# Two layers of attention, convolution and pooling branches with gated feed-forward

A Trainium2 kernel in raw Bass, and a series of changes to it. Each change is traced through the code, then its result is given.

For each of two layers the sync engine streams 136 weight units through the four slots of `raw`. ScalarE writes a rounded high part of each unit into `w_hi`, and VectorE, or GpSimd for a few units, subtracts it from `raw` to give `w_lo`; TensorE then adds three products of high and low parts in PSUM. Unit U_MT is the exception: its matmuls read `raw` itself, so only two of its columns are split, to keep the counts going. TensorE accumulates in the banks of `acc`, transposes through `tp` and uses `misc` for small products, while ScalarE and VectorE empty them. Counting semaphores order the engines: `raw_in`, `hi_done`, `lo_done`, `pool_lo` and `unit_used` for the weights, and pairs of full and free counts for the PSUM banks.

## The inputs

The reference program's inputs, by name, type and shape:

~~~text
x: float32 [1, 256, 1024]
positions: int32 [1, 256]
mix_norm_pre: float32 [2, 1024]
w_in: float32 [2, 1024, 5280]
q_norm: float32 [2, 384]
w_uq: float32 [2, 384, 768]
kv_norm: float32 [2, 256]
w_uk: float32 [2, 256, 512]
w_uv: float32 [2, 256, 512]
w_attn_o: float32 [2, 512, 1024]
conv_w: float32 [2, 31, 512]
conv_b: float32 [2, 512]
conv_ln_g: float32 [2, 512]
conv_ln_b: float32 [2, 512]
w_conv_o: float32 [2, 512, 1024]
pool_w: float32 [2, 4, 128, 128]
pool_scale: float32 [2, 512]
w_pool_o: float32 [2, 512, 1024]
w_mix_o: float32 [2, 1024, 1024]
mix_norm_post: float32 [2, 1024]
ffn_norm_pre: float32 [2, 1024]
w_gate: float32 [2, 1024, 2816]
w_up: float32 [2, 1024, 2816]
w_down: float32 [2, 2816, 1024]
ffn_norm_post: float32 [2, 1024]
~~~

## The kernel

This version passes the check below. Parts that the changes do not touch are left out, as marked.

~~~python
from contextlib import ExitStack
import concourse.bass as bass
import numpy as np
from concourse import mybir
F32 = mybir.dt.float32
F32R = mybir.dt.float32r
I32 = mybir.dt.int32
ALU = mybir.AluOpType
ACT = mybir.ActivationFunctionType
AX_X = mybir.AxisListType.X
P = 128
LAYERS, SEQ, D = 2, 256, 1024
TOK = SEQ // P
KD = D // P
HEADS, NOPE, ROPE, VDIM = 8, 64, 32, 64
QK = NOPE + ROPE
HR = ROPE // 2
Q_RANK, KV_RANK = 384, 256
CONV, TAPS = 512, 31
CT = CONV // P
POOL_WINDOWS = (2, 4, 8, 16)
D_FF = 2816
FT = D_FF // P
EPS = 1e-6
MASKED = -2.0 ** 127
TWO_PI = 6.283185307179586
PI_BELOW = 3.1415925
ROUND = 12582912.0
TURN = (6.28125, 0.0019350051879882812, 3.01991598196e-07)
WU = 1024
RING = 4
(U_G, U_A, U_CQ, U_CKV, U_Q, U_POOL, U_K, U_V, U_MT, U_GATE, U_POOLO, U_ATTNO, U_CONVO, U_MIX, U_FFN,
 U_LAST, U_DOWN, UNITS) = (0, 4, 8, 12, 16, 19, 23, 24, 25, 26, 50, 54, 58, 62, 70, 110, 114, 136)
CKV_W = KV_RANK + ROPE
FULL_CHUNKS = 5
LAST_W = D_FF - 512 * FULL_CHUNKS
POOL_LO = {(l, u) for l in range(LAYERS) for u in (U_FFN, U_FFN + 1, U_FFN + 3)}
POOL_LO |= {(0, 1), (0, 3)} | {(l, u) for l in range(1, LAYERS) for u in (0, 1, 3)}
def on_pool(g):
    return (g // UNITS, g % UNITS) in POOL_LO
def lo_count(g):
    return sum(on_pool(i) == on_pool(g) for i in range(g + 1))
PAIR = (("G", "CQ", "Q", "K", "GATE0", "GATE2", "GATE4", "POOLO", "ATTNO", "CONVO", "MIX",
# ... lines 44 to 46 left out
WIDE = ("MIX", "DOWN")
LAST_UNIT = (
# ... lines 49 to 52 left out
FULL = (len(PAIR[0]), len(PAIR[1]) - len(WIDE))
FREED = len(PAIR[0]) - len(WIDE)
def freed(pair, use):
    before = PAIR[pair][:PAIR[pair].index(use)]
    return len([u for u in before if u not in WIDE])
def fulls(pair, use):
    upto = PAIR[pair][:PAIR[pair].index(use) + 1]
    return len([u for u in upto if pair == 0 or u not in WIDE])
TP = (["X0", "X1", "X2", "X3", "HC0", "HC1", "CQ0", "CQ1", "CKV0", "CKV1", "Q0", "Q1", "Q2", "Q3", "MT0", "MT1",
       "K0", "K1", "K2", "K3", "P0", "P1", "P2", "P3", "O0", "P4", "P5", "P6", "P7", "O1",
       "M0", "M1", "M2", "M3", "F0", "F1", "F2", "F3"] + [f"H{i}" for i in range(10)] + ["HL0", "HL1"])
TPN = {name: n for n, name in enumerate(TP)}
T_USES = len(TP)
HI_OF = [n for n in TP if n[:2] != "HC" and n[0] not in "PQK"]
MUL_OF = [n for n in TP if n[0] in "XF"]
def tp_fulls(n):
    return len([i for i in range(n % 2, n + 1, 2) if TP[i] != "MT1"])
TP_FULL = (tp_fulls(T_USES - 2), tp_fulls(T_USES - 1))
M_Q, M_D, M_S, M_STAT = 0, 1, 2, 6
M_USES = 7
R_X, R_CQ, R_CKV, R_MIX, R_F, R_DOWN, NSTAT = 0, 2, 4, 6, 8, 10, 12
STAT_WIDTH = [D, D, Q_RANK, Q_RANK, KV_RANK, KV_RANK, D, D, D, D, D, D]
C_PRE, C_PREF, C_QN, C_KVN, C_PS, C_CB, C_LG, C_LB, C_CW, NPAR = 0, 8, 16, 19, 21, 25, 29, 33, 37, 161
K_ID, K_FREQ, K_ONE, K_MASK, K_BAND, NCONST = 0, 128, 144, 272, 400, 1936
BANDW = SEQ + P
H_CQ, H_CKV, H_O, H_POOL, H_CONV = 0, 3, 5, 9, 13
STEPS = HEADS // 2 * TOK
TAP_ORDER = [(c, k) for k in range(TAPS) for c in range(CT)]
GATES = 24
def after_gate(i):
    half = i // 2
    if i % 2 == 0:
        return (half - 1 if 0 <= half - 1 < STEPS else None, half - 2 if 0 <= half - 2 < STEPS else None, None)
    return None, None, half - 2 if 0 <= half - 2 < STEPS else None
O_AFTER = (12, 20)
def unit_scales(u):
    if U_Q <= u < U_POOL:
        return [(0, HEADS * QK, C_QN + u - U_Q)]
    if u in (U_K, U_V):
        return [(0, 512, C_KVN), (512, WU, C_KVN + 1)]
    if U_POOLO <= u < U_ATTNO:
        i = (u - U_POOLO) % 2
        return [(0, 512, C_PS + 2 * i), (512, WU, C_PS + 2 * i + 1)]
    return None
def build(nc, W, par_d, const_d, gain_d, x_d, pos_d, out_d):
    with ExitStack() as ctx:
        def sb(name, shape, dt=F32):
            return ctx.enter_context(nc.sbuf_tensor(name, shape, dt))
        def sem(name):
            return ctx.enter_context(nc.semaphore(name))
# ... lines 103 to 159 left out
        acc = ctx.enter_context(nc.psum_tensor("acc", [P, 4, 512], F32))
        tp = ctx.enter_context(nc.psum_tensor("tp", [P, 2, 512], F32))
        misc = ctx.enter_context(nc.psum_tensor("misc", [P, 2, 512], F32))
        raw_in = [sem(f"raw_in{s}") for s in range(RING)]
        hi_done = sem("hi_done")
        lo_done = sem("lo_done")
        pool_lo = sem("pool_lo")
        unit_used = sem("unit_used")
        full = [sem(f"full{b}") for b in range(2)]
        free = [sem(f"free{b}") for b in range(4)]
        tp_full = [sem(f"tp_full{b}") for b in range(2)]
        tp_free = [sem(f"tp_free{b}") for b in range(2)]
        tp_hi = sem("tp_hi")
        mul_done = sem("mul_done")
        misc_full = [sem(f"misc_full{b}") for b in range(2)]
        misc_free = [sem(f"misc_free{b}") for b in range(2)]
        const_in = sem("const_in")
        late_in = sem("late_in")
        x_in = [sem(f"x_in{t}") for t in range(TOK)]
        setup = sem("setup")
        ang_ready = sem("ang_ready")
        tables = sem("tables")
        half_set = sem("half_set")
        rhalf_done = sem("rhalf_done")
        mask_in = sem("mask_in")
        x_ready = [sem(f"x_ready{t}") for t in range(TOK)]
        ssq_done = sem("ssq_done")
        r_done = sem("r_done")
        mean_done = sem("mean_done")
        gain_in = sem("gain_in")
        yg_done = sem("yg_done")
        pad_zero = sem("pad_zero")
# ... lines 192 to 216 left out
        def tokens(t):
            return slice(t * P, (t + 1) * P)
        def split3(ap, a):
            return ap.rearrange("p (a b) -> p a b", a=a)
        def f(ap):
            return ap.bitcast(F32)
        def lo_ready(eng, g):
            eng.wait_ge(pool_lo if on_pool(g) else lo_done, lo_count(g))
        def acc_full(eng, l, b, use):
            pair, t = b // 2, b % 2
            if use in WIDE:
                pair, t = 0, b // 2
            if t == 0:
                eng.wait_ge(full[pair], l * FULL[pair] + fulls(pair, use))
            else:
                eng.wait_ge(unit_used, l * UNITS + LAST_UNIT[pair][use] + 1)
        def acc_freed(eng, l, b, use):
            eng.wait_ge(free[b], l * FREED + freed(b // 2, use) + 1)
        def tp_filled(eng, l, n):
            if TP[n] == "MT1":
                eng.wait_ge(unit_used, l * UNITS + U_MT + 1)
            else:
                eng.wait_ge(tp_full[n % 2], l * TP_FULL[n % 2] + tp_fulls(n))
        def tp_emptied(eng, l, n):
            eng.wait_ge(tp_free[n % 2], l * (T_USES // 2) + n // 2 + 1)
        def hi_stored(eng, l, n):
            eng.wait_ge(tp_hi, l * len(HI_OF) + HI_OF.index(TP[n]) + 1)
        def misc_emptied(eng, l, b, use):
            eng.wait_ge(misc_free[b], l * M_USES + use + 1)
        def stat_ready(eng, l, n):
            eng.wait_ge(r_done, l * NSTAT + n + 1)
        def rstd(l, n):
            return rstd_all[:, l * NSTAT + n:l * NSTAT + n + 1]
        @block.sync
        def _(sp):
            sp.dma_start(x[:, 0, :], x_d[0:P, :]).then_inc(x_in[0], 16)
            sp.dma_start(const[:, 0:K_ONE], const_d[:, 0:K_ONE]).then_inc(const_in, 16)
            sp.dma_start(par[:, :, :], par_d).then_inc(const_in, 16)
            sp.dma_start(pos_i[:, :], pos_d).then_inc(const_in, 16)
            def load(l, u, width):
                g = l * UNITS + u
                if g >= RING:
                    if (g - RING) % UNITS == U_MT:
                        sp.wait_ge(unit_used, g - RING + 1)
                    else:
                        lo_ready(sp, g - RING)
                sp.dma_start(raw[:, g % RING, 0:width], W[g * P:(g + 1) * P, 0:width]
                             ).then_inc(raw_in[g % RING], 16)
            def load_gain(l, n):
                if l or n:
                    sp.wait_ge(yg_done, l * 8 + n * 4)
                sp.dma_start(gain[:, :], gain_d[l * 2 + n:l * 2 + n + 1, :].to_broadcast((P, D))
                             ).then_inc(gain_in, 16)
            for l in range(LAYERS):
                for u in range(UNITS):
                    load(l, u, unit_width(u))
                    if u == U_CQ:
                        load_gain(l, 0)
                    if u == U_FFN + 12:
                        load_gain(l, 1)
            for t in range(TOK):
                for h in range(2):
                    sp.wait_ge(x_ready[t], 4 * (LAYERS - 1) + 3 + h)
                    k = slice(512 * h, 512 * (h + 1))
                    sp.dma_start(out_d[t * P:(t + 1) * P, k], x[:, t, k]).then_inc(stored, 16)
            sp.wait_ge(stored, 16 * 2 * TOK)
        @block.tensor
        def _(pe):
            def mm3(out, a_hi, a_lo, b_hi, b_lo, start, stop):
                pe.matmul(out, a_hi, b_hi, start=start, stop=False)
                pe.matmul(out, a_hi, b_lo, start=False, stop=False)
                return pe.matmul(out, a_lo, b_hi, start=False, stop=stop)
            XT, HT = (xT_hi, xT_lo), (hT_hi, hT_lo)
            def tok_mm(g, t, kts, width, banks, srcT, first, last):
                s_hi, s_lo = srcT
                s = g % RING
                for i, kt in enumerate(kts):
                    for j, b in enumerate(banks):
                        c = (i * len(banks) + j) * width
                        mm = mm3(b, s_hi[:, kt, tokens(t)], s_lo[:, kt, tokens(t)],
                                 w_hi[:, s, c:c + width], w_lo[:, s, c:c + width], kt == first, kt == last)
                return mm
            pe.wait_ge(const_in, 48)
            for l in range(LAYERS):
                base = l * UNITS
                def unit_ready(u):
                    lo_ready(pe, base + u)
                def bank_free(b, use):
                    pair = b // 2
                    i = PAIR[pair].index(use)
                    last = PAIR[pair][i - 1] if i else "DOWN" if l else None
                    if last in WIDE:
                        pe.wait_ge(x_ready[b // 2], (l if i else l - 1) * 4 + 2 * WIDE.index(last) + b % 2 + 1)
                    elif last:
                        pe.wait_ge(free[b], l * FREED + freed(pair, use))
                def tp_wait(n):
                    if l * (T_USES // 2) + n // 2:
                        pe.wait_ge(tp_free[n % 2], l * (T_USES // 2) + n // 2)
                def misc_wait(b, use):
                    if l * M_USES + use:
                        pe.wait_ge(misc_free[b], l * M_USES + use)
                def col_group(u0, n, per, width, pair, use, srcT, kt0=0, beside=None, after=None, mid=None):
                    for i in range(n):
                        if beside:
                            beside(i)
                        unit_ready(u0 + i)
                        for t in range(TOK):
                            b = 2 * pair + t
                            if i == 0:
                                bank_free(b, use)
                            if t == 1 and i == n - 1 and mid:
                                mid()
                            kts = [kt0 + i * per + k for k in range(per)]
                            mm = tok_mm(base + u0 + i, t, kts, width, [acc[:, b, 0:width]], srcT,
                                        kt0, kt0 + n * per - 1)
                            if t == 1:
                                mm.then_inc(unit_used, 1)
                            elif i == n - 1:
                                mm.then_inc(full[pair], 1)
                        if after:
                            after(i)
                def transposes(n, blocks):
                    b = n % 2
                    tp_wait(n)
                    for i, (src, rows) in enumerate(blocks):
                        mm = pe.transpose(tp[0:rows, b, i * P:(i + 1) * P], src, ident)
                    mm.then_inc(tp_full[b], 1)
                def x_transposes(l, name, t):
                    for h in range(2):
                        if name == "X" and l == 0:
                            pe.wait_ge(x_in[t], 16)
                        else:
                            pe.wait_ge(x_ready[t], l * 4 + (h + 1 if name == "F" else h - 1))
                        n = l * T_USES + TPN[f"{name}{2 * t + h}"]
                        b = n % 2
# ... lines 352 to 357 left out
                def first_group(u0, name, use):
                    for t in range(TOK):
                        if t == 1:
                            x_transposes(l, name, 1)
                        bank_free(t, use)
                        for i in range(4):
                            if i % 2 == 0:
                                tp_emptied(pe, l, TPN[f"{name}{2 * t + i // 2}"])
                            if t == 0:
                                unit_ready(u0 + i)
                            mm = tok_mm(base + u0 + i, t, [2 * i, 2 * i + 1], 512, [acc[:, t, :]], XT, 0, KD - 1)
                            if t == 1:
                                mm.then_inc(unit_used, 1)
                            elif i == 3:
                                mm.then_inc(full[0], 1)
                def wide_group(u0, n, use, srcT, waits, ahead=None):
                    def one(i, t):
# ... lines 375 to 379 left out
                        if t == 1:
                            mm.then_inc(unit_used, 1)
                        elif i == n - 1:
                            mm.then_inc(full[0], 1)
                    for first, last in [(0, 2)] + [(i, i + 1) for i in range(2, n - 4)] + [(n - 4, n)]:
                        for t in range(TOK):
                            for i in range(first, last):
                                if t == 0:
                                    waits(i)
                                    unit_ready(u0 + i)
                                elif i == n - 1 and ahead:
                                    ahead()
                                one(i, t)
                if l == 0:
                    x_transposes(0, "X", 0)
                first_group(U_G, "X", "G")
                col_group(U_A, 4, 2, 512, 1, "A", XT)
                def hc_transposes(i):
                    if i == 1:
                        for t in range(TOK):
                            acc_freed(pe, l, 2 + t, "A")
                            transposes(TPN["HC0"] + t, [(hc[:, t, c * P:(c + 1) * P], P) for c in range(CT)])
                col_group(U_CQ, 4, 2, Q_RANK, 0, "CQ", XT, beside=hc_transposes)
                def cq_transposes(i):
                    if i == 2:
                        for t in range(TOK):
                            acc_freed(pe, l, t, "CQ")
                            transposes(TPN["CQ0"] + t, [(cq[:, t, c * P:(c + 1) * P], P) for c in range(3)])
                col_group(U_CKV, 4, 2, CKV_W, 1, "CKV", XT, beside=cq_transposes)
                for i in range(3):
                    unit_ready(U_Q + i)
                    for t in range(TOK):
                        if i == 0:
                            tp_emptied(pe, l, TPN["CQ0"] + t)
# ... lines 414 to 416 left out
                        if t == 1:
                            mm.then_inc(unit_used, 1)
                        elif i == 2:
                            mm.then_inc(full[0], 1)
# ... lines 421 to 449 left out
                col_group(U_V, 1, 2, 512, 1, "V", HT, kt0=H_CKV)
                unit_ready(U_MT)
                for h in range(2):
                    misc_emptied(pe, l, h, M_D)
                    n = TPN["MT0"] + h
                    tp_wait(n)
                    for g in range(2 * h, 2 * h + 2):
                        s = (base + U_MT) % RING
                        mm = pe.matmul(tp[:, n % 2, (g % 2) * SEQ:(g % 2 + 1) * SEQ], raw[:, s, g * P:(g + 1) * P],
                                       pooled[:, g, :], start=True, stop=True)
                    mm.then_inc(tp_full[n % 2] if h == 0 else unit_used, 1)
                def k_transposes(n):
                    hh, t = n // 2, n % 2
# ... lines 463 to 484 left out
                def p_transposes(n):
                    t = n % 2
                    pe.wait_ge(exp_done, l * STEPS + (n + 1))
                    transposes(TPN[f"P{n}"], [(probs[:, n % 2, i, k * P:(k + 1) * P], P)
                                              for i in range(2) for k in range(t + 1)])
# ... lines 490 to 499 left out
                def o_transposes(half):
                    for t in range(TOK):
                        misc_emptied(pe, l, t, M_S + 2 * half + 1)
                    transposes(TPN[f"O{half}"], [(o_sb[:, t, c * P:(c + 1) * P], P)
                                                 for c in range(2 * half, 2 * half + 2) for t in range(TOK)])
# ... lines 505 to 520 left out
                def norm_mean():
                    pe.wait_ge(csum_done, l * 4 + 2)
                    misc_wait(0, M_STAT)
                    pe.matmul(misc[:, 0, 0:SEQ], ones, csum[:, 0, :], start=True, stop=True
                              ).then_inc(misc_full[0], 1)
# ... lines 526 to 532 left out
                def norm_spread():
                    pe.wait_ge(diag_done, l * TOK + TOK)
                    pe.matmul(misc[:, 1, 0:SEQ], ones, diag[:, :], start=True, stop=True
                              ).then_inc(spread, 1)
                def pool_beside(i):
                    if i == 0:
                        for h in range(2):
                            tp_emptied(pe, l, TPN["MT0"] + h)
                        norm_mean()
# ... lines 542 to 569 left out
                def hid_transposes(name, chunk, tiles):
                    for t in range(TOK):
                        acc_freed(pe, l, 2 + t, chunk)
                        transposes(TPN[name] + t, [(hid[:, t, c * P:(c + 1) * P], P) for c in range(tiles)])
# ... lines 574 to 580 left out
                def down_waits(i):
                    if i == 2:
                        hid_transposes("HL0", "FL", 2)
                    if i % 4 == 0:
                        for t in range(TOK):
                            tp_emptied(pe, l, TPN["H0"] + i // 2 + t)
                wide_group(U_DOWN, FT, "DOWN", HT, down_waits,
                           (lambda: x_transposes(l + 1, "X", 0)) if l + 1 < LAYERS else None)
        @block.scalar
        def _(act):
            act.dma_start(x[:, 1, :], x_d[P:2 * P, :]).then_inc(x_in[1], 16)
            act.preload_act_table(ACT.Sigmoid)
            for l in range(LAYERS):
                base = l * UNITS
                def hi(u):
                    g = base + u
                    s, width = g % RING, split_width(u)
                    act.wait_ge(raw_in[s], 16 * (g // RING + 1))
                    if g >= RING:
                        act.wait_ge(unit_used, g - RING + 1)
                    for first, end, col in unit_scales(u) or [(0, width, None)]:
                        by = 1.0 if col is None else par[:, l, col:col + 1]
                        ins = act.activation(w_hi[:, s, first:end], raw[:, s, first:end], ACT.Copy, scale=by)
                    ins.then_inc(hi_done, 1)
                def his(first, last):
                    for u in range(first, last):
                        hi(u)
                def bank(b, use):
                    acc_full(act, l, b, use)
                def stat(n):
                    stat_ready(act, l, n)
                    return rstd(l, n)
                def square(n, src, scale=1.0, at=None):
                    i = (l if at is None else at) * NSTAT + n
                    if i:
                        act.wait_ge(ssq_done, i)
# ... lines 617 to 623 left out
                def hi_T(name, dst, by=1.0):
                    n = TPN[name]
                    tp_filled(act, l, n)
                    w = dst.shape[1] * dst.shape[2]
                    act.activation(dst, split3(tp[0:dst.shape[0], n % 2, 0:w], dst.shape[1]), ACT.Copy, scale=by
                                   ).then_inc(tp_hi, 1)
                def wide_square(at, n, t, use):
                    acc_full(act, at, 2 * t, use)
                    square(n, acc[:, 2 * t:2 * t + 2, :].rearrange("p a n -> p (a n)"), at=at)
                def x_square(n, t, count):
                    act.wait_ge(x_ready[t], count)
                    square(n, x[:, t, :])
                def entry(u0, name, n, post, at, r_post, count):
                    if post:
                        wide_square(at, r_post, 0, post)
                    his(u0, u0 + (3 if post else 1))
                    for h in range(2):
                        hi_scaled(f"{name}{h}", xT_hi[:, 4 * h:4 * h + 4, tokens(0)])
                    if post:
                        wide_square(at, r_post + 1, 1, post)
                    his(u0 + (3 if post else 1), u0 + 4)
                    if post:
                        x_square(n, 0, count)
                    else:
                        act.wait_ge(x_in[0], 16)
                        square(n, x[:, 0, :])
                    for h in range(2):
                        hi_scaled(f"{name}{2 + h}", xT_hi[:, 4 * h:4 * h + 4, tokens(1)])
                    if post:
                        x_square(n + 1, 1, count)
                    else:
                        act.wait_ge(x_in[1], 16)
                        square(n + 1, x[:, 1, :])
                if l == 0:
                    entry(U_G, "X", R_X, None, 0, 0, 0)
                else:
                    entry(U_G, "X", R_X, "DOWN", l - 1, R_DOWN, l * 4)
                his(4, 6)
# ... lines 662 to 717 left out
                def store_T(name, dst):
                    n = TPN[name]
                    tp_filled(act, l, n)
                    act.activation(dst, split3(tp[0:QK, n % 2, :], 4), ACT.Copy).then_inc(tp_free[n % 2], 1)
                def store_q(hh):
                    for t in range(TOK):
                        store_T(f"Q{2 * hh + t}", q_t[hh][0:QK, :, tokens(t)])
# ... lines 725 to 739 left out
                for t in range(TOK):
                    bank(2 + t, "V")
                    act.activation(v_sb[:, t, :], acc[:, 2 + t, :], ACT.Copy,
                                   scale=rstd(l, R_CKV + t)).then_inc(free[2 + t], 1)
                his(29, 30)
                for h in range(2):
                    hi_T(f"MT{h}", hT_hi[:, H_POOL + 2 * h:H_POOL + 2 * h + 2, :])
# ... lines 747 to 751 left out
                def conv_square():
                    act.wait_ge(centred, l + 1)
                    act.activation(sq[:, :, :], xc, ACT.Square).then_inc(sq_done, 1)
                def conv_silu():
                    act.wait_ge(scaled_done, l + 1)
                    for c in range(CT):
                        act.activation(sq[:, c, :], xc[:, c, :], ACT.Silu, scale=par[:, l, C_LG + c:C_LG + c + 1],
                                       bias=par[:, l, C_LB + c:C_LB + c + 1]).then_inc(csilu, 1)
                    act.wait_ge(csilu, l * CT + CT)
                    act.activation(hT_hi[:, H_CONV:H_CONV + CT, :], sq[:, :, :], ACT.Copy).then_inc(conv_hi, 1)
                def store_p(m):
                    n = TPN[f"P{m}"]
                    tp_filled(act, l, n)
                    if m >= 2:
                        act.wait_ge(pv_done, l * STEPS + (m - 1))
                    blocks = 2 * (m % 2 + 1)
                    act.activation(pT[:, m % 2, 0:blocks, :], split3(tp[:, n % 2, 0:blocks * P], blocks),
                                   ACT.Copy).then_inc(tp_free[n % 2], 1)
                def exponentials(n):
                    keys = (n % 2 + 1) * P
                    act.wait_ge(max_done, l * STEPS + (n + 1))
                    for i in range(2):
                        e = act.activation(probs[:, n % 2, i, 0:keys], misc[:, n % 2, i * keys:(i + 1) * keys],
                                           ACT.Exp, bias=nmx[:, n % 2, i:i + 1],
                                           accum_out=rsum[:, n % 2, i:i + 1])
                    e.then_inc(exp_done, 1)
                for i in range(GATES):
# ... lines 779 to 786 left out
                            act.activation(gates[:, t, branch * D + 512 * h:branch * D + 512 * (h + 1)],
                                           acc[:, 2 * pair + t, :], ACT.Tanh,
                                           scale=rhalf[:, l * TOK + t:l * TOK + t + 1]
                                           ).then_inc(free[2 * pair + t], 1)
                    if i < 2:
                        for n in range(2 * i, 2 * i + 2):
                            store_T(f"K{n}", k_t[i][0:QK, :, tokens(n % 2)])
                    if i in O_AFTER:
                        half_ = O_AFTER.index(i)
                        hi_T(f"O{half_}", hT_hi[:, H_O + 2 * half_:H_O + 2 * half_ + 2, :])
                    s_n, p_n, _ = after_gate(i)
                    if p_n is not None:
                        store_p(p_n)
                    if s_n is not None:
                        exponentials(s_n)
                    if i == 18:
                        act.preload_act_table(ACT.Silu)
                conv_square()
                his(54, 57)
                conv_silu()
                his(57, 65)
                for t in range(TOK):
                    hi_T(f"M{t}", xT_hi[:, 0:4, tokens(t)], 0.5)
                his(65, 68)
                for t in range(TOK):
                    hi_T(f"M{2 + t}", xT_hi[:, 4:8, tokens(t)], 0.5)
                his(68, 70)
                entry(U_FFN, "F", R_F, "MIX", l, R_MIX, l * 4 + 2)
                his(74, 78)
                for t in range(TOK):
                    bank(t, "F0")
                    act.activation(sg[:, t, :], acc[:, t, :], ACT.Silu, scale=stat(R_F + t)
                                   ).then_inc(free[t], 1)
                his(78, 82)
                for j in range(1, FULL_CHUNKS):
                    his(U_FFN + 8 * j + 4, U_FFN + 8 * j + 8)
                    for t in range(TOK):
                        bank(t, f"F{j}")
                        acc_freed(act, l, 2 + t, f"F{j - 1}")
                        act.activation(sg[:, t, :], acc[:, t, :], ACT.Silu, scale=rstd(l, R_F + t)
                                       ).then_inc(free[t], 1)
                    for t in range(TOK):
                        hi_T(f"H{2 * (j - 1) + t}", hT_hi[:, 4 * (j - 1):4 * j, tokens(t)])
                    his(U_FFN + 8 * j + 8, U_FFN + 8 * j + 12)
                his(114, 116)
                for t in range(TOK):
                    bank(t, "FL")
                    acc_freed(act, l, 2 + t, "F4")
                    act.activation(sg[:, t, 0:LAST_W], acc[:, t, 0:LAST_W], ACT.Silu, scale=rstd(l, R_F + t)
                                   ).then_inc(free[t], 1)
                act.preload_act_table(ACT.Sigmoid)
                for t in range(TOK):
                    hi_T(f"H{8 + t}", hT_hi[:, FT - 6:FT - 2, tokens(t)])
                his(116, 120)
                for t in range(TOK):
                    hi_T(f"HL{t}", hT_hi[:, FT - 2:FT, tokens(t)])
                his(120, 136)
            for t in range(TOK):
                wide_square(LAYERS - 1, R_DOWN + t, t, "DOWN")
        @block.vector
        def _(dve):
# ... lines 848 to 855 left out
                    k = slice(512 * h, 512 * (h + 1))
                    dve.tensor_tensor(acc[:, 2 * t + h, :], acc[:, 2 * t + h, :], gain[:, k], ALU.mult
                                      ).then_inc(yg_done, 1)
                stat_ready(dve, l, n)
                for h in range(2):
                    k = slice(512 * h, 512 * (h + 1))
                    dve.wait_ge(yg_done, at + h + 1)
                    dve.scalar_tensor_tensor(out=x[:, t, k], in0=acc[:, 2 * t + h, :], scalar=rstd(l, n),
                                             in1=x[:, t, k], op0=ALU.mult, op1=ALU.add).then_inc(x_ready[t], 1)
            for l in range(LAYERS):
                base = l * UNITS
                def lo(u):
                    g = base + u
                    if on_pool(g):
                        return
                    s, width = g % RING, split_width(u)
                    dve.wait_ge(hi_done, g + 1)
                    for first, end, col in unit_scales(u) or []:
                        ins = dve.scalar_tensor_tensor(
                            out=w_lo[:, s, first:end], in0=raw[:, s, first:end], scalar=par[:, l, col:col + 1],
                            in1=f(w_hi[:, s, first:end]), op0=ALU.mult, op1=ALU.subtract)
                    if not unit_scales(u):
                        ins = dve.tensor_tensor(w_lo[:, s, 0:width], raw[:, s, 0:width], f(w_hi[:, s, 0:width]),
                                                ALU.subtract)
                    ins.then_inc(lo_done, 1)
                def los(first, last):
                    for u in range(first, last):
                        lo(u)
                def scaled(name, tiles, width, col):
                    n = TPN[name]
                    tp_filled(dve, l, n)
                    g = par[:, l, col:col + tiles].unsqueeze(2).to_broadcast((P, tiles, width))
                    v = split3(tp[:, n % 2, 0:tiles * width], tiles)
                    dve.tensor_tensor(v, v, g, ALU.mult).then_inc(mul_done, 1)
                def lo_T(name, dst, src_hi):
                    n = TPN[name]
                    hi_stored(dve, l, n)
                    a = dst.shape[1]
                    dve.tensor_tensor(dst, split3(tp[0:dst.shape[0], n % 2, 0:a * dst.shape[2]], a), f(src_hi),
                                      ALU.subtract).then_inc(tp_free[n % 2], 1)
                def x_parts(name, t, col, between=None):
                    for h in range(2):
                        scaled(f"{name}{2 * t + h}", 4, P, col + 4 * h)
                    if between is not None:
                        lo(between)
                    for h in range(2):
                        k = slice(4 * h, 4 * h + 4)
                        lo_T(f"{name}{2 * t + h}", xT_lo[:, k, tokens(t)], xT_hi[:, k, tokens(t)])
                def bank(b, use):
                    acc_full(dve, l, b, use)
# ... lines 906 to 921 left out
                tapped = [0]
                def taps(count):
                    for c, k in TAP_ORDER[tapped[0]:tapped[0] + count]:
                        i = l * len(TAP_ORDER) + tapped[0]
                        src = hcT[:, c, k:k + SEQ]
                        w = par[:, l, C_CW + c * TAPS + k:C_CW + c * TAPS + k + 1]
                        if k == 0:
                            ins = dve.tensor_scalar(cacc[:, c, :], src, w, par[:, l, C_CB + c:C_CB + c + 1],
                                                    ALU.mult, ALU.add)
                        else:
                            dve.wait_ge(conv_dve, i - CT + 1)
                            ins = dve.scalar_tensor_tensor(out=cacc[:, c, :], in0=src, scalar=w, in1=cacc[:, c, :],
                                                           op0=ALU.mult, op1=ALU.add)
                        ins.then_inc(conv_dve, 1)
                        tapped[0] += 1
                if l:
                    post_norm(l - 1, 0, 1)
                x_parts("X", 0, C_PRE, 0 if l == 0 else None)
                los(1 if l == 0 else 0, 3)
                if l:
                    post_norm(l - 1, 1, 1)
                x_parts("X", 1, C_PRE)
                los(3, 11)
                for t in range(TOK):
                    bank(2 + t, "A")
                    acc_freed(dve, l, t, "G")
                    stat_ready(dve, l, R_X + t)
                    dve.scalar_tensor_tensor(out=hc[:, t, :], in0=acc[:, 2 + t, :], scalar=rstd(l, R_X + t),
                                             in1=sg[:, t, :], op0=ALU.mult, op1=ALU.mult).then_inc(free[2 + t], 1)
                los(11, 12)
                for t in range(TOK):
                    tp_emptied(dve, l, TPN["HC0"] + t)
                taps(4)
                los(12, 13)
                taps(3)
                for u in range(13, 16):
                    lo(u)
                    taps(2)
                los(16, 17)
                for t in range(TOK):
                    lo_T(f"CQ{t}", hT_lo[:, H_CQ:H_CQ + 3, tokens(t)], hT_hi[:, H_CQ:H_CQ + 3, tokens(t)])
                los(17, 18)
                taps(1)
                for u in range(18, 22):
                    lo(u)
                    taps(2)
                for t in range(TOK):
                    lo_T(f"CKV{t}", hT_lo[:, H_CKV:H_CKV + 2, tokens(t)], hT_hi[:, H_CKV:H_CKV + 2, tokens(t)])
                taps(3)
                los(22, 23)
                taps(2)
                if l == 0:
                    dve.wait_ge(tables, 1)
# ... lines 975 to 978 left out
                rope(qr, qr).then_inc(q_roped, 1)
                los(23, 24)
                taps(3)
                los(24, 25)
                for t in range(TOK):
                    acc_freed(dve, l, 2 + t, "CKV")
                k0 = Q_RANK + KV_RANK
                dve.wait_ge(q_roped, l + 1)
                rope(k_sb[:, :, :].rearrange("p t (h d) -> p t h d", h=HEADS)[:, :, :, NOPE:QK],
                     cq[:, :, k0:k0 + ROPE].unsqueeze(2)).then_inc(k_roped, 1)
                los(25, 26)
                taps(3)
                for u in range(26, 30):
                    lo(u)
                    taps(3)
                for h in range(2):
                    k = slice(H_POOL + 2 * h, H_POOL + 2 * h + 2)
                    lo_T(f"MT{h}", hT_lo[:, k, :], hT_hi[:, k, :])
                def conv_centre():
# ... lines 998 to 1000 left out
                    misc_emptied(dve, l, 0, M_STAT)
                    dve.sem_inc(centred, 1)
                def conv_var():
                    dve.wait_ge(misc_full[1], l * 2 + 2)
# ... lines 1005 to 1009 left out
                def conv_scale():
# ... lines 1011 to 1013 left out
                    misc_emptied(dve, l, 1, M_STAT)
                    dve.sem_inc(scaled_done, 1)
                def conv_parts():
                    dve.wait_ge(conv_hi, l + 1)
                    dve.tensor_tensor(hT_lo[:, H_CONV:H_CONV + CT, :], sq[:, :, :],
                                      f(hT_hi[:, H_CONV:H_CONV + CT, :]), ALU.subtract).then_inc(conv_lo, 1)
# ... lines 1020 to 1052 left out
                def gate_both(branch, h, use):
                    for t in range(TOK):
                        gate(branch, h, t, use).then_inc(free[2 * h + t], 1)
# ... lines 1056 to 1100 left out
                los(73, 82)
                def hidden(t, use, width):
                    bank(2 + t, use)
                    acc_freed(dve, l, t, use)
# ... lines 1105 to 1131 left out
        def _(pool):
# ... lines 1133 to 1136 left out
            def link(ins):
                linked[0] += 1
                ins.then_inc(setup, 1)
                pool.wait_ge(setup, linked[0])
# ... lines 1141 to 1158 left out
            for l in range(LAYERS):
                base = l * UNITS
                def norm(n, at=None):
                    i = (l if at is None else at) * NSTAT + n
                    pool.wait_ge(ssq_done, i + 1)
                    by = float(QK) if n in (R_CQ, R_CQ + 1) else 1.0
                    pool.tensor_scalar(mean2[:, i:i + 1], ssq[:, i:i + 1], by / STAT_WIDTH[n], by * EPS,
                                       ALU.mult, ALU.add).then_inc(mean_done, 1)
                    pool.wait_ge(mean_done, i + 1)
                    pool.tensor_tensor(rstd_all[:, i:i + 1], mean2[:, i:i + 1], half[:, :], ALU.pow
                                       ).then_inc(r_done, 1)
                def lo(u):
                    g = base + u
                    assert on_pool(g)
                    s = g % RING
                    pool.wait_ge(hi_done, g + 1)
                    pool.tensor_tensor(w_lo[:, s, :], raw[:, s, :], f(w_hi[:, s, :]), ALU.subtract
                                       ).then_inc(pool_lo, 1)
                if l == 0:
                    lo(1)
                    lo(3)
                    pool.dma_start(const[:, K_ONE:NCONST], const_d[:, K_ONE:NCONST]).then_inc(late_in, 16)
                    norm(R_X)
                    norm(R_X + 1)
                else:
                    norm(R_DOWN, l - 1)
                    lo(0)
                    lo(1)
                    norm(R_DOWN + 1, l - 1)
                    lo(3)
                    norm(R_X)
                    norm(R_X + 1)
# ... lines 1191 to 1215 left out
                for h in range(2):
                    for t in range(TOK):
                        acc_freed(pool, l, 2 * h + t, "ATTNO")
                        s = gates[:, t, 2 * D + 512 * h:2 * D + 512 * (h + 1)]
                        pool.tensor_tensor(s, s, gates[:, t, 512 * h:512 * (h + 1)], ALU.add
                                           ).then_inc(summed, 1)
                norm(R_MIX)
                lo(U_FFN)
                lo(U_FFN + 1)
                norm(R_MIX + 1)
                lo(U_FFN + 3)
                norm(R_F)
                norm(R_F + 1)
            norm(R_DOWN, LAYERS - 1)
            norm(R_DOWN + 1, LAYERS - 1)
def split_width(u):
    return 2 if u == U_MT else unit_width(u)
def unit_width(u):
    if U_CQ <= u < U_CKV:
        return 2 * Q_RANK
    if U_CKV <= u < U_Q:
        return 2 * CKV_W
    if U_Q <= u < U_POOL:
        return HEADS * QK
    return 512 if u == U_MT else WU
def weight_stream(a):
    out = np.zeros((LAYERS, UNITS, P, WU), np.float32)
    def put(u0, w, per):
        L, K, n = w.shape
        t = w.reshape(L, K // (P * per), per, P, n).transpose(0, 1, 3, 2, 4)
        out[:, u0:u0 + K // (P * per), :, 0:per * n] = t.reshape(L, K // (P * per), P, per * n)
    w = a["w_in"]
# ... lines 1248 to 1257 left out
    pw = a["pool_w"]
    put(U_MT, pw.transpose(0, 2, 1, 3).reshape(LAYERS, P, 4 * P), 1)
    for g in range(6):
        put(U_GATE + 4 * g, gate[:, :, 512 * g:512 * (g + 1)], 2)
# ... lines 1262 to 1272 left out
    put(U_DOWN, a["w_down"], 1)
    return out.reshape(LAYERS * UNITS * P, WU)
def parameters(a):
    cols = [a[name].reshape(LAYERS, -1, P).transpose(2, 0, 1)
# ... lines 1277 to 1293 left out
def kernel(**inputs):
# ... lines 1295 to 1306 left out
    args = [nc.dram_tensor(name, v.shape, mybir.dt.from_np(v.dtype), kind="ExternalInput").ap()
            for name, v in arrays.items()]
    out = nc.dram_tensor("out_rows", (SEQ, D), F32, kind="ExternalOutput").ap()
# ... lines 1310 to 1313 left out
~~~

## The check

Each version is built for the chip and then run in the instruction-level simulator with its race detector on. The run must end, and the outputs must be finite and agree with the reference within bounds. A version can fail by a data race (a PSUM bank conflict among them), a semaphore race, a deadlock, NaN or inf, wrong values, a read of memory that it has not written, or a refusal by the build. The simulator fills memory that was never written with NaN and refuses most reads of bytes that still belong to an earlier tile.

## Change 1, to the kernel above

~~~diff
--- before.py
+++ after.py
@@ -594,10 +594,13 @@
                 base = l * UNITS
                 def hi(u):
                     g = base + u
-                    s, width = g % RING, split_width(u)
+                    s, width = g % RING, unit_width(u)
                     act.wait_ge(raw_in[s], 16 * (g // RING + 1))
                     if g >= RING:
                         act.wait_ge(unit_used, g - RING + 1)
+                    if u == U_MT:
+                        act.sem_inc(hi_done, 1)
+                        return
                     for first, end, col in unit_scales(u) or [(0, width, None)]:
                         by = 1.0 if col is None else par[:, l, col:col + 1]
                         ins = act.activation(w_hi[:, s, first:end], raw[:, s, first:end], ACT.Copy, scale=by)
@@ -868,8 +871,11 @@
                     g = base + u
                     if on_pool(g):
                         return
-                    s, width = g % RING, split_width(u)
+                    s, width = g % RING, unit_width(u)
                     dve.wait_ge(hi_done, g + 1)
+                    if u == U_MT:
+                        dve.sem_inc(lo_done, 1)
+                        return
                     for first, end, col in unit_scales(u) or []:
                         ins = dve.scalar_tensor_tensor(
                             out=w_lo[:, s, first:end], in0=raw[:, s, first:end], scalar=par[:, l, col:col + 1],
@@ -1228,8 +1234,6 @@
                 norm(R_F + 1)
             norm(R_DOWN, LAYERS - 1)
             norm(R_DOWN + 1, LAYERS - 1)
-def split_width(u):
-    return 2 if u == U_MT else unit_width(u)
 def unit_width(u):
     if U_CQ <= u < U_CKV:
         return 2 * Q_RANK
~~~

For unit U_MT, hi and lo stop splitting two columns and instead raise hi_done and lo_done by sem_inc after their waits, and split_width is removed. Two things are to be checked: whether hi_done reaches each count only after the activations of all units up to it have finished, and whether lo_done reaches each count only after the DVE subtractions of all units up to it have finished.

An ordinary unit ends in `ins.then_inc(hi_done, 1)` on an activation, so its increment fires when that activation completes, and ScalarE's FIFO queue keeps these increments in unit order. U_MT is unit 25, and its increment is now `act.sem_inc(hi_done, 1)`, attached to no activation. In layer 0 the waits in front of it are `raw_in[1]` at 112 and `unit_used` at 22. The second covers units 0 to 21, and with them the first 22 increments of `hi_done`. The activations of units 22, 23 and 24 may still be queued.

The Trainium skill's PSUM page says that a sequencer-only instruction waits for earlier ones to be dispatched, not completed. The bare increment can therefore lift `hi_done` from 22 to 23 while unit 22's activation is unfinished. In `lo(22)` the line `dve.wait_ge(hi_done, g + 1)` asks for 23, passes, and the subtraction reads `w_hi` slot 2 too early.

The `lo_done` increment stands behind a wait for 26, a count that needs unit 24's activation as well. It comes after `lo(22)` in the DVE's order, so the fault is met at `hi_done`.

Verdict: it fails with a semaphore race.

Result: the version failed with a semaphore race.

~~~text
SemaphoreRace: Activation (I-5316) increments semaphore 104:hi_done from 25 to 26 and is not ordered after DVE (I-6704)'s wait for it >= 23, which can be met by Activation (I-5292) (incremented it to 23) and also by this update: on hardware the wait may pass after either.
~~~

## Change 2, to the kernel above

This one passes the check and is taken as given; a later change starts from it.

~~~diff
--- before.py
+++ after.py
@@ -594,7 +594,7 @@
                 base = l * UNITS
                 def hi(u):
                     g = base + u
-                    s, width = g % RING, split_width(u)
+                    s, width = g % RING, unit_width(u)
                     act.wait_ge(raw_in[s], 16 * (g // RING + 1))
                     if g >= RING:
                         act.wait_ge(unit_used, g - RING + 1)
@@ -868,8 +868,11 @@
                     g = base + u
                     if on_pool(g):
                         return
-                    s, width = g % RING, split_width(u)
+                    s, width = g % RING, unit_width(u)
                     dve.wait_ge(hi_done, g + 1)
+                    if u == U_MT:
+                        dve.sem_inc(lo_done, 1)
+                        return
                     for first, end, col in unit_scales(u) or []:
                         ins = dve.scalar_tensor_tensor(
                             out=w_lo[:, s, first:end], in0=raw[:, s, first:end], scalar=par[:, l, col:col + 1],
@@ -1228,8 +1231,6 @@
                 norm(R_F + 1)
             norm(R_DOWN, LAYERS - 1)
             norm(R_DOWN + 1, LAYERS - 1)
-def split_width(u):
-    return 2 if u == U_MT else unit_width(u)
 def unit_width(u):
     if U_CQ <= u < U_CKV:
         return 2 * Q_RANK
~~~

## Change 3, on top of change 2

~~~diff
--- before.py
+++ after.py
@@ -596,6 +596,9 @@
                     g = base + u
                     s, width = g % RING, unit_width(u)
                     act.wait_ge(raw_in[s], 16 * (g // RING + 1))
+                    if u == U_MT:
+                        act.sem_inc(hi_done, 1)
+                        return
                     if g >= RING:
                         act.wait_ge(unit_used, g - RING + 1)
                     for first, end, col in unit_scales(u) or [(0, width, None)]:
~~~

For unit U_MT, hi now waits only on raw_in, raises hi_done by sem_inc and returns before the unit_used wait and the activation. Two things are to be checked: whether hi_done reaches each count only after every earlier unit's activation into w_hi has finished, and whether later writes of w_hi and w_lo stay ordered behind the matmuls that read those slots without U_MT's wait on unit_used.

U_MT is unit 25 and uses slot 1. In layer 0 `hi` now asks only for `raw_in[1]` at 16 * 7 = 112, then executes `act.sem_inc(hi_done, 1)` and returns. The load behind that count waited through `lo_ready` for unit 21's subtraction, which itself follows unit 21's activation. So the wait vouches for 22 increments of `hi_done`. Units 22, 23 and 24 add theirs with `ins.then_inc(hi_done, 1)` on activations that may still be in ScalarE's queue.

By the Trainium skill's PSUM page, semaphore operations run on the sequencer, which waits only for the dispatch of earlier engine instructions. The increment meant as the 26th can thus land as the 23rd. `lo(22)` waits for 23 in `dve.wait_ge(hi_done, g + 1)`, and can subtract `w_hi` slot 2 before unit 22's activation has filled it.

As for `unit_used`, U_MT no longer writes `w_hi` or `w_lo`. The next writer of `w_hi` slot 1 is `hi(29)`, which still waits for `unit_used` at 26, past the matmuls of units 21 and 25. That place holds; the count of `hi_done` is what breaks.

Verdict: it fails with a semaphore race.

Result: the version failed with a semaphore race.

~~~text
SemaphoreRace: Activation (I-5315) increments semaphore 104:hi_done from 25 to 26 and is not ordered after DVE (I-6702)'s wait for it >= 23, which can be met by Activation (I-5292) (incremented it to 23) and also by this update: on hardware the wait may pass after either.
~~~

## Change 4, to the kernel above

~~~diff
--- before.py
+++ after.py
@@ -173,6 +173,7 @@
         mul_done = sem("mul_done")
         misc_full = [sem(f"misc_full{b}") for b in range(2)]
         misc_free = [sem(f"misc_free{b}") for b in range(2)]
+        d_hi = sem("d_hi")
         const_in = sem("const_in")
         late_in = sem("late_in")
         x_in = [sem(f"x_in{t}") for t in range(TOK)]
@@ -256,10 +257,7 @@
             def load(l, u, width):
                 g = l * UNITS + u
                 if g >= RING:
-                    if (g - RING) % UNITS == U_MT:
-                        sp.wait_ge(unit_used, g - RING + 1)
-                    else:
-                        lo_ready(sp, g - RING)
+                    lo_ready(sp, g - RING)
                 sp.dma_start(raw[:, g % RING, 0:width], W[g * P:(g + 1) * P, 0:width]
                              ).then_inc(raw_in[g % RING], 16)
             def load_gain(l, n):
@@ -395,7 +393,7 @@
                 first_group(U_G, "X", "G")
                 col_group(U_A, 4, 2, 512, 1, "A", XT)
                 def hc_transposes(i):
-                    if i == 1:
+                    if i == 2:
                         for t in range(TOK):
                             acc_freed(pe, l, 2 + t, "A")
                             transposes(TPN["HC0"] + t, [(hc[:, t, c * P:(c + 1) * P], P) for c in range(CT)])
~~~

The change adds a semaphore d_hi, makes load wait through lo_ready for every slot including U_MT's, and issues the HC transposes at i == 2 of the CQ group. Two things are to be checked: whether raw's U_MT slot is reloaded only after the matmuls that read it have finished, and whether the first two CQ units can become ready before the HC transposes are issued.

U_MT is unit 25, in slot 1, and its matmuls take `raw[:, s, g * P:(g + 1) * P]` as an operand, not `w_hi` or `w_lo`. The next load into that slot is unit 29, 1024 columns wide. `load` now guards it with `lo_ready(sp, g - RING)`. Units 1 and 3 of layer 0 are on the Pool, so this asks for `lo_done` at 26 - 2 = 24, the increment of `lo(25)`.

`unit_ready(U_MT)` makes the PE wait for the same 24. One increment therefore releases both the DMA that overwrites the slot and the matmuls that read it. The PE must still pass `misc_emptied(pe, l, h, M_D)` and `tp_wait(n)`, while the sync queue may start at once. Unit 29's gate weights can land in `raw` slot 1 before or during the U_MT matmuls, which is a data race on `raw`.

The CQ place holds. The DVE runs `los(3, 11)`, which includes `lo(8)` and `lo(9)`, before it writes `hc`, so units 8 and 9 become ready without the HC transposes. `d_hi` is only allocated.

Verdict: it fails with a data race.

Result: the version failed with a data race.

~~~text
RaceCondition: Single-core race (core 0)
READ(raw) without proper synchronization with prior op WRITE(raw) that updates raw_in1 to 128, but this READ only waited on raw_in1 >= 112. The prior op is SDMA packets on HWDGE queue of SP (qSPDynamicHW) engines 0,1,2,3,4,5,6,7,8,9,10,11,12,13,14,15 (#34 on engine 0).
Prior Instruction I-112 :  SP DMACopy wait:S[lo_done]>=24 out=[dt.float32@raw_set+1024:[[4096, 128], [1, 1024]]] in=[dt.float32@weights_set+3801088:[[1024, 128], [1, 1024]]] queue=qSPDynamicHW mode=Copy oob_is_err=True cce_op=AluOpType.bypass single_packet=False ant_dge_precooked=True  update:S[raw_in1]+=16
[cut]
~~~
